# A change to a kernel

A Trainium2 kernel in raw Bass for eight cores. Each change is traced through the code before it is run; then its result is given, and at the end why.

## The inputs

From the reference program:

~~~python
D_MODEL = 2048
BATCH = 8
SEQ = 2048
DEPTH = 4
CHUNK = 64
QBLK = 128
EPS = 1e-6
A_HEADS = 8
A_NOPE = 128
A_ROPE = 64
A_VDIM = 128
A_QLORA = 512
A_KVLORA = 256
ROPE_THETA = 10000.0
B_HEADS = 8
B_HDIM = 128
B_PREV = 8
B_BAND = (B_PREV + 1) * CHUNK
REL_CLIP = 128
SG_WIDTH = D_MODEL
SG_GROUPS = 8
SG_LEN = 128
A_WIDTH = A_HEADS * A_VDIM
B_WIDTH = B_HEADS * B_HDIM
AB_WIDTH = A_WIDTH + B_WIDTH
AB_IN = A_QLORA + A_KVLORA + A_ROPE + 3 * B_WIDTH + AB_WIDTH
N_EVEN = (DEPTH + 1) // 2
N_ODD = DEPTH // 2
kernel_name = "hybrid_mla_bandattn_gmlp_sandwich_adaln"
def setup_inputs(seed: int = 0) -> dict:
    key = jax.random.key(seed)
    ks = jax.random.split(key, 20)
    f32 = jnp.float32
    nrm = lambda k, shp, s: jax.random.normal(k, shp, f32) * s
    return {
        "x": nrm(ks[0], (BATCH, SEQ, D_MODEL), 1.0),
        "c": nrm(ks[1], (BATCH, D_MODEL), 1.0),
        "w_mod": nrm(ks[2], (DEPTH, D_MODEL, 3 * D_MODEL), 0.5 * D_MODEL ** -0.5),
        "b_mod": nrm(ks[3], (DEPTH, 3 * D_MODEL), 0.01),
        "g_pre": 1.0 + nrm(ks[4], (DEPTH, D_MODEL), 0.05),
        "g_post": 1.0 + nrm(ks[5], (DEPTH, D_MODEL), 0.05),
        "ab_w_in": nrm(ks[6], (N_EVEN, D_MODEL, AB_IN), D_MODEL ** -0.5),
        "a_g_q": 1.0 + nrm(ks[7], (N_EVEN, A_QLORA), 0.05),
        "a_w_uq": nrm(ks[8], (N_EVEN, A_QLORA, A_HEADS * (A_NOPE + A_ROPE)), A_QLORA ** -0.5),
        "a_g_kv": 1.0 + nrm(ks[9], (N_EVEN, A_KVLORA), 0.05),
        "a_w_ukv": nrm(ks[10], (N_EVEN, A_KVLORA, A_HEADS * (A_NOPE + A_VDIM)), A_KVLORA ** -0.5),
        "b_rel_bias": nrm(ks[11], (N_EVEN, B_HEADS, 2 * REL_CLIP + 1), 0.5),
        "ab_w_out": nrm(ks[12], (N_EVEN, AB_WIDTH, D_MODEL), AB_WIDTH ** -0.5),
        "sg_w_in": nrm(ks[13], (N_ODD, D_MODEL, 3 * SG_WIDTH), D_MODEL ** -0.5),
        "sg_ln_g": 1.0 + nrm(ks[14], (N_ODD, SG_WIDTH), 0.05),
        "sg_ln_b": nrm(ks[15], (N_ODD, SG_WIDTH), 0.01),
        "sg_w_s": nrm(ks[16], (N_ODD, SG_GROUPS, SG_LEN, SG_LEN), 0.5 * SG_LEN ** -0.5),
        "sg_b_s": 1.0 + nrm(ks[17], (N_ODD, SG_GROUPS, SG_LEN), 0.05),
        "sg_w_out": nrm(ks[18], (N_ODD, SG_WIDTH, D_MODEL), SG_WIDTH ** -0.5),
    }
~~~

## The kernel

This version passes the check below. Parts that the changes do not touch are left out, as marked.

~~~python
import numpy as np
from contextlib import ExitStack
import concourse.bass as bass
import concourse.mybir as mybir
from concourse.bass_utils import run_bass_kernel_spmd
F32 = mybir.dt.float32
BF16 = mybir.dt.bfloat16
AF = mybir.ActivationFunctionType
ALU = mybir.AluOpType
S = 2048
D = 2048
DEPTH = 4
EPS = 1e-6
# ... lines 14 to 24 stand in the diff
        self.w = {}
        self.r = {}
        self.pr = {}
        self.ow = (None, 0)
        self.closed = False
# ... lines 30 to 33 left out
class Prog:
    NS = 16
    def __init__(self, nc, es):
        self.nc = nc
        self.sem = {e: es.enter_context(nc.semaphore("s_" + e)) for e in CE}
# ... lines 39 to 54 left out
    def _publish(self, r, w, wp, key, val):
# ... lines 56 to 64 left out
        for t in wp:
# ... lines 66 to 70 left out
            else:
                if t.w.get(key, 0) < val:
                    t.w[key] = val
# ... lines 74 to 79 stand in the diff
            if xs:
                mine = [t for t in (*w, *wp) if t.psum]
# ... lines 82 to 84 left out
                for t in xs:
                    for d_ in (t.w, t.r, t.pr):
                        for k, v in d_.items():
                            if k != eng and waits.get(k, 0) < v:
                                waits[k] = v
                own = waits.get(eng)
# ... lines 91 to 104 left out
        for t in wp:
            _merge(waits, t.r)
            if not t.closed:
                _merge(waits, t.pr)
        if eng == "pe":
            waits.pop("pe", None)
        elif xs:
# ... lines 112 to 123 left out
            else:
                waits.pop(eng, None)
        if dma:
# ... lines 127 to 130 left out
            if self.dval[q][slot] > 0:
                waits[key] = max(waits.get(key, 0), self.dval[q][slot])
            self.dval[q][slot] += 16
            self._publish(r, w, wp, key, self.dval[q][slot])
            inc = (self.dsem[q][slot], 16)
# ... lines 136 to 157 left out
        self.stream[eng].append((waits, fn, inc))
    def emit(self, eng, e):
        seen = {}
        for waits, fn, inc in self.stream[eng]:
            for k, v in waits.items():
# ... lines 163 to 166 left out
            if fn is not None:
                ins = fn(e)
                if inc is not None:
                    ins.then_inc(inc[0], inc[1])
def build(depth=DEPTH):
    Tok.ALL = []
    nc = bass.Bass("TRN2", target_bir_lowering=False)
    def din(name, shape, dt=F32):
        return nc.dram_tensor(name, list(shape), dt, kind="ExternalInput").ap()
# ... lines 176 to 179 left out
    w_mod = din("w_mod", [4, D, 6144])
    b_mod = din("b_mod", [4, 6144])
    g_pre = din("g_pre", [4, D])
    g_post = din("g_post", [4, D])
    ab_w_in = din("ab_w_in", [2, D, 5952])
    a_g_q = din("a_g_q", [2, 512])
    a_w_uq = din("a_w_uq", [2, 512, 1536])
    a_g_kv = din("a_g_kv", [2, 256])
    a_w_ukv = din("a_w_ukv", [2, 256, 2048])
# ... lines 189 to 200 left out
    XS = [dscr("XA", [S, D], F32), dscr("XB", [S, D], F32)]
    MODROW = dscr("MODROW", [4, 3, D], F32)
    VR = dscr("VR", [S, D], F32)
    es = ExitStack()
# ... lines 205 to 218 stand in the diff
        ccol_t = sb("ccol_t", [128, 16], F32)
        P = Prog(nc, es)
# ... lines 221 to 226 stand in the diff
        st_t = [Tok("st%d" % i) for i in range(8)]
        st2_t = [Tok("st2_%d" % i) for i in range(16)]
        X_t = {id(XS[0]): [Tok("XA%d" % i) for i in range(16)], id(XS[1]): [Tok("XB%d" % i) for i in range(16)],
               id(out): [Tok("out%d" % i) for i in range(16)], id(x_in): [Tok("xin%d" % i) for i in range(16)]}
        MR_t = [[Tok("MR%d_%d" % (l, k)) for k in range(3)] for l in range(4)]
        VR_t = [Tok("VR%d" % i) for i in range(16)]
        def gt(r, ks, ts_):
# ... lines 234 to 244 stand in the diff
            return Wb(a, n).bitcast(F32)
        def WT(a, n):
            return Wt[a:a + n]
        def bank(b):
            return PS[:, b * 512:(b + 1) * 512]
        def mm(o, lhsT, rhs, start, stop, r, w, sig, skip=False):
            if skip:
                P.op("pe", lambda e: e.matmul(o, lhsT, rhs, start=start, stop=stop, skip_group_check=True), r=r, w=w, sig=sig)
            else:
                P.op("pe", lambda e: e.matmul(o, lhsT, rhs, start=start, stop=stop), r=r, w=w, sig=sig)
        def act(o, i, func, r, w=(), wp=(), bias=None, scale=None, accum=None):
            kw = {}
            if bias is not None:
                kw["bias"] = bias
            if scale is not None:
                kw["scale"] = scale
            if accum is not None:
                kw["accum_out"] = accum
            P.op("act", lambda e: e.activation(out=o, in_=i, func=func, **kw), r=r, w=w, wp=wp)
# ... lines 264 to 268 left out
        def stt(eng, o, i0, sc, i1, op0, op1, r, w=(), wp=()):
            P.op(eng, lambda e: e.scalar_tensor_tensor(o, i0, sc, i1, op0, op1), r=r, w=w, wp=wp)
        def tt(eng, o, i0, i1, op, r, w=(), wp=()):
            P.op(eng, lambda e: e.tensor_tensor(o, i0, i1, op), r=r, w=w, wp=wp)
        def cp(eng, o, i, r, w=(), wp=()):
            P.op(eng, lambda e: e.tensor_copy(o, i), r=r, w=w, wp=wp)
        def recip(o, i, r, w=(), wp=()):
            P.op("dve", lambda e: e.reciprocal(o, i), r=r, w=w, wp=wp)
        def mset(eng, o, val, w=(), wp=()):
            P.op(eng, lambda e: e.memset(o, val), w=w, wp=wp)
        def dma(q, o, i, r=(), w=(), wp=()):
            P.op(q, lambda e: e.dma_start(out=o, in_=i), r=r, w=w, wp=wp, dma=True)
        def dmaT(o, i, r=(), w=(), wp=()):
            P.op("sp", lambda e: e.dma_start_transpose(out=o, in_=i), r=r, w=w, wp=wp, dma=True)
# ... lines 283 to 291 left out
        def tile(t):
            return slice(t * 128, (t + 1) * 128)
        def rstd_of(c, s_, n, k=0):
# ... lines 295 to 299 left out
        def strip_rows(v):
            return v.rearrange("(j c) -> j c", c=512).unsqueeze(1).to_broadcast([4, 32, 512])
# ... lines 302 to 327 stand in the diff
            dma("sp", ccol_t[:], ccol[:, :], wp=[c_t])
# ... lines 329 to 335 stand in the diff
        def xbuf(t):
# ... lines 337 to 344 left out
        def h_scale(x, xt, ht, htt):
            c, s_ = newst()
            act(ht, x, AF.Square, r=xt, w=s_ + htt, accum=st[:, c:c + 1])
            rs = rstd_of(c, s_, D)
            stt("dve", x, x, rs, Rf(A_KB, 8), ALU.mult, ALU.mult, r=xt + s_ + RT(A_KB, 8), w=xt)
# ... lines 350 to 356 stand in the diff
            def chain_a(t):
                bs = 4 * (t % 2)
                ps = PS[:, bs * 512:(bs + 4) * 512]
                pt = PS_t[bs:bs + 4]
                x, xt = xbuf(t)
                c, s_ = newst()
# ... lines 363 to 366 left out
                dma("sp", Xnext[tile(t), :], x, r=xt, w=[X_t[id(Xnext)][t]])
# ... lines 368 to 376 left out
            if not last:
                load_ab(l + 1)
# ... lines 379 to 388 stand in the diff
                        loadx(t + 3)
                else:
                    if t >= 1:
                        chain_b(t - 1)
                        if t + 2 < 16:
# ... lines 394 to 399 stand in the diff
        def load_lowrank_rest(i):
            wload(Wb(0, 10).rearrange("p (k c) -> p k c", c=320), ab_w_in[i, :, 512:832], WT(0, 10))
# ... lines 402 to 404 left out
        def cq_tile(t, hr, yr, wcq, wcqt, late=None):
# ... lines 406 to 422 left out
        def ckv_pass(hr, yr):
# ... lines 424 to 472 left out
            for t in range(16):
                ckv(t)
                qr(t)
                if t % 4 == 3:
# ... lines 477 to 480 left out
                    sv, svt = stage(8, t)
                    put(sv, svt, 0, Y[:, 8, cols], w=gt(yr, [8], ts4))
                    put(sv, svt, 1, Rb(24, 4)[:, cols], w=RT(24 + t // 4, 1))
                    put(sv, svt, 2, Y[:, 10, cols], w=gt(yr, [10], ts4))
                    put(sv, svt, 3, Y[:, 11, cols], w=gt(yr, [11], ts4))
# ... lines 486 to 492 stand in the diff
            ROPE_C = [3, 5, 7, 9]
# ... lines 494 to 505 left out
            def ldtb(m):
                a = 24 + 2 * (m % 2)
# ... lines 508 to 522 stand in the diff
                else:
                    cp("dve", o, bank(b)[:, cols], r=[PS_t[b]], w=w)
            def group(items, done):
                st_ = {}
                fs = []
                def mk(k, f):
# ... lines 529 to 535 stand in the diff
                            fb["busy"] = None
                    return run
                for k, (f, c) in enumerate(items):
                    fs.append((mk(k, f), c))
                return fs
            def proj(nkc, wv, wt, rhs, tg, done):
                def one(kc):
                    def f(b, last):
                        rv, rt = rhs(kc, tg)
                        mm(bank(b), wv[:, kc, :], rv, kc == 0, last, r=wt + rt, w=[PS_t[b]], sig=last)
                    return f
                return group([(one(kc), 1.0) for kc in range(nkc)], done)
# ... lines 548 to 555 left out
            def tgs(tg):
                return slice(tg * 512, (tg + 1) * 512)
# ... lines 558 to 582 stand in the diff
                    wa = 16 + 8 * (n % 2)
                    if which == "q":
                        wv, wt, nkc, rhs = Wb(wa + 4, 1).rearrange("p (k c) -> p k c", c=128), WT(wa + 4, 1), 4, rhs_cq
                    else:
                        wv, wt, nkc, rhs = Wb(wa + 5, 1).rearrange("p (k c) -> p k c", c=256)[:, :, 0:128], WT(wa + 5, 1), 2, rhs_ckv
                else:
                    wa = 4 * (n % 2) + (0 if which == "q" else 8)
                    wv, wt, nkc, rhs = Wb(wa, 4).rearrange("p (k c) -> p k c", c=128), WT(wa, 4), 16, rhs_h
                eng = "dve"
                def done(b):
                    evac(eng, Rb(a, 4)[:, tgs(tg)], b, slice(0, 512), RT(a + tg, 1))
                return proj(nkc, wv, wt, rhs, tg, done)
            def va_fill(n, tg):
# ... lines 596 to 599 left out
                for j in range(4):
                    for kc in range(2):
                        def f(b, last, j=j, kc=kc):
                            t = 4 * tg + j
                            if kc == 0:
                                lv, lt = Y[:, 8, tile(t)], gt(yr, [8], [t])
                            else:
                                lv, lt = Rb(24, 4)[:, tile(t)], RT(24 + tg, 1)
# ... lines 608 to 614 stand in the diff
                items = []
                for j in range(2):
                    for kc in range(16):
                        def f(b, last, j=j, kc=kc):
                            t = 2 * t2 + j
                            mm(bank(b)[:, j * 256:(j + 1) * 256], H[:, kc, tile(t)], wv[:, kc, :], kc == 0, kc == 15,
                               r=gt(hr, [kc], [t]) + WT(24, 8), w=[PS_t[b]], sig=last)
                        items.append((f, 0.55))
# ... lines 623 to 671 stand in the diff
                    a = 8 * (k % 2)
                    return Wb(a, 8), WT(a, 8)
                return RG[yr][:, 12 * 2048:14 * 2048], gt(yr, [12, 13], T16)
            def m_load():
                k = mstate["load"]
                mstate["load"] += 1
                buf, toks = mbuf(k)
                mod_load(*mq[k], buf, toks)
            def m_mm():
                k = mstate["mm"]
                mstate["mm"] += 1
# ... lines 683 to 689 stand in the diff
                    for kt in range(4 * g + 4):
# ... lines 691 to 697 stand in the diff
                        if u < 4:
                            tiles.append((t_, 0, 128 * (u + 1), u))
# ... lines 700 to 702 left out
            jobs = []
# ... lines 704 to 708 left out
            def ptb(k):
                a = 28 + k % 8
# ... lines 711 to 717 stand in the diff
                qa, ka = qbuf(n), kbuf(n)
                q_, k_ = Rb(qa, 4), Rb(ka, 4)
                if n < 8:
                    rc = ROPE_C[n // 2]
                    kc = 10 + n % 2
# ... lines 723 to 727 left out
                else:
# ... lines 729 to 734 left out
                    elif kind == 3:
                        tt("dve", bank(b)[:, 0:128], bank(b)[:, 0:128], tb[:, 256:384], ALU.add, r=RT(a, 2), w=[PS_t[b]])
                    act(pt[:, c0:c1], ps, AF.Exp, r=[PS_t[b]], w=ptt, scale=128.0 ** -0.5)
# ... lines 738 to 763 stand in the diff
                if n < 6 and n_a:
                    if min(n_a, (n * 40 + hj) * n_a // 230) > mstate["mm"]:
# ... lines 766 to 776 left out
            ldw(1)
# ... lines 778 to 786 stand in the diff
            cur[0] = -1
            nj = len(jobs)
            n_head = [40] * 8 + [28] * 8
            for x in range(nj + LA):
                if x < nj:
                    n = jobs[x][0]
# ... lines 793 to 798 stand in the diff
                            ldw(n + 2)
# ... lines 800 to 803 left out
                        if n + 1 < 8:
# ... lines 805 to 810 stand in the diff
                    hj += 1
                    poll(n, hj)
                    while fl and em < tot * hj / n_head[n]:
# ... lines 814 to 825 stand in the diff
        def odd_layer(i, l, hr, mods, next_wcq):
            yr = 1 - hr
            H, Y = G[hr], G[yr]
# ... lines 829 to 841 left out
            def tmpb():
# ... lines 843 to 858 stand in the diff
                    for j in range(8):
                        fc = half * 8 + j
# ... lines 861 to 872 left out
                dma("sp", VR[tile(t), cg * 512:(cg + 1) * 512], s_, r=stt_, wp=[VR_t[t]])
# ... lines 874 to 884 left out
            def v_load(t):
                a = 8 + 8 * (t % 2)
                dma("sp", Rf(a, 8), VR[tile(t), :], r=[VR_t[t]], w=RT(a, 8))
            def v_norm(t):
                a = 8 + 8 * (t % 2)
                va = 24 + 4 * (t % 2)
                act(Rb(va, 4), Rf(a, 8), AF.Identity, r=RT(a, 8) + [st2_t[t]], w=RT(va, 4), bias=st2[:, 2 * t + 1:2 * t + 2], scale=st2[:, 2 * t:2 * t + 1])
# ... lines 892 to 969 left out
            for p in range(12):
# ... lines 971 to 976 left out
                steps = 16 if p < 4 else 8
# ... lines 978 to 984 stand in the diff
                        todo -= 1
                        if todo == 0 and p < 11:
# ... lines 987 to 1008 stand in the diff
                            unit(2 * pr + s // 4, s % 4)
# ... lines 1010 to 1045 left out
                dma("sp", x, x_in[tile(t), :], r=[X_t[id(x_in)][t]], w=xt)
# ... lines 1047 to 1084 left out
        def whole():
# ... lines 1086 to 1088 left out
            for l in range(depth):
# ... lines 1090 to 1093 left out
                if l % 2 == 0:
# ... lines 1095 to 1101 left out
                    if l:
                        late = []
                        for t in range(16):
                            cq_tile(t, hr, yr, G[yr][:, :, 1536:2048], lambda kc: gt(yr, [kc], range(12, 16)), late)
                        for f in late:
# ... lines 1107 to 1117 stand in the diff
                    if not last:
# ... lines 1119 to 1123 left out
                    def wo(cg, n):
# ... lines 1125 to 1131 stand in the diff
                Xcur = Xnext
        whole()
        fin_ = {}
        for t in X_t[id(out)]:
            _merge(fin_, t.w)
        P.stream["sp"].append((fin_, None, None))
        with nc.Block() as block:
            @block.tensor
            def _(e):
# ... lines 1141 to 1160 left out
        return np.ascontiguousarray(np.asarray(v, dtype=f).reshape(-1, 128).T)
    def cols(m):
        return np.ascontiguousarray(np.concatenate([col(m[l]) for l in range(m.shape[0])], axis=1))
# ... lines 1164 to 1166 left out
    idx = np.minimum(cc - kk + 128, 256)
# ... lines 1168 to 1174 left out
    half = 32
    freqs = (10000.0 ** (-np.arange(half, dtype=f) / f(half))).astype(f)
    ang = (np.arange(S, dtype=f)[:, None] * freqs[None, :]).astype(f)
    co, si = np.cos(ang).astype(f), np.sin(ang).astype(f)
    def tiles(m):
        return np.ascontiguousarray(m.reshape(16, 128, 64).transpose(1, 0, 2).reshape(128, 1024), dtype=f)
# ... lines 1181 to 1193 left out
def kernel(**inputs):
# ... lines 1195 to 1200 left out
    for b in range(8):
# ... lines 1202 to 1204 left out
        else:
            m["x"] = np.ascontiguousarray(inputs["x"][b], dtype=np.float32)
            m["ccol"] = np.ascontiguousarray(np.asarray(inputs["c"][b], dtype=np.float32).reshape(-1, 128).T)
        in_maps.append(m)
    res = run_bass_kernel_spmd(nc, in_maps, core_ids=list(range(8)))
    return np.stack([np.asarray(r["out"]) for r in res.results], axis=0).astype(np.float32)
~~~

## The check

Each version is built for the chip and then run in the instruction-level simulator with its race detector on. The run must end, and the outputs must be finite and agree with the reference within bounds. A version can fail by a data race, a semaphore race, a deadlock, NaN or inf, wrong values, a read of memory that it has not written, or a refusal by the build. The simulator fills memory that was never written with NaN and refuses most reads of bytes that still belong to an earlier tile.

## Change 1, to the kernel above

~~~diff
--- before.py
+++ after.py
@@ -14,11 +14,12 @@
 NEG = -30000.0
 CE = ("pe", "act", "dve", "pool")
 class Tok:
-    __slots__ = ("name", "w", "r", "closed", "pr", "psum", "ow")
+    __slots__ = ("name", "w", "r", "closed", "pr", "psum", "ow", "al")
     ALL = []
     def __init__(self, name, psum=False):
         self.name = name
         self.psum = psum
+        self.al = ()
         self.reset()
         Tok.ALL.append(self)
     def reset(self):
@@ -74,6 +75,9 @@
     def op(self, eng, fn, r=(), w=(), wp=(), sig=True, dma=False):
         self.nops += 1
         waits = {}
+        r = [u for t in r for u in (t, *t.al)]
+        w = [u for t in w for u in (t, *t.al)]
+        wp = [u for t in wp for u in (t, *t.al)]
         mine = ()
         if eng != "pe":
             xs = [t for t in (*r, *w, *wp) if t.psum]
@@ -205,14 +209,13 @@
     with es:
         def sb(name, shape, dt):
             return es.enter_context(nc.sbuf_tensor(name, list(shape), dt))
-        RG = [sb("RG0", [128, 32768], BF16), sb("RG1", [128, 32768], BF16)]
-        G = [RG[r][:].rearrange("p (k t) -> p k t", t=2048) for r in range(2)]
+        RG = [sb("RG0", [128, 32800], BF16), sb("RG1", [128, 32800], BF16)]
+        G = [RG[r][:, 0:32768].rearrange("p (k t) -> p k t", t=2048) for r in range(2)]
         W = sb("W", [128, 16384], BF16)
-        R = sb("R", [128, 11 * 2048], BF16)
+        R = sb("R", [128, 11 * 2048 + 32], BF16)
         PS = es.enter_context(nc.psum_tensor("PS", [128, 4096], F32))
         csrep = sb("csrep", [128, 512], BF16)
         acc = sb("acc", [128, 512], F32)
-        ones = sb("ones", [128, 128], BF16)
         st = sb("st", [128, 64], F32)
         st2 = sb("st2", [128, 32], F32)
         crep_t = sb("crep_t", [128, 16], F32)
@@ -221,6 +224,8 @@
         GT = [[[Tok("G%d_%d_%d" % (r, k, t)) for t in range(16)] for k in range(16)] for r in range(2)]
         Wt = [Tok("W%d" % i) for i in range(32)]
         Rt = [Tok("R%d" % i) for i in range(44)]
+        V_t = [Tok("V%d" % i) for i in range(8)]
+        GX_t = [Tok("GX%d" % i) for i in range(2)]
         PS_t = [Tok("PS%d" % i, psum=True) for i in range(8)]
         c_t = Tok("consts")
         acc_t = Tok("acc")
@@ -234,11 +239,19 @@
             return [GT[r][k][t] for k in ks for t in ts_]
         T16 = range(16)
         def Rb(a, n):
-            return R[:, a * 512:(a + n) * 512]
+            x = 32 if a >= 24 else 0
+            assert a >= 24 or a + n <= 24
+            return R[:, a * 512 + x:(a + n) * 512 + x]
         def Rf(a, n):
             return Rb(a, n).bitcast(F32)
         def RT(a, n):
-            return Rt[a:a + n]
+            ks = []
+            for k in range(a, a + n):
+                if 16 <= k < 24:
+                    ks += V_t[(k - 16) * 1024 // 1032:((k - 15) * 1024 - 1) // 1032 + 1]
+                else:
+                    ks.append(Rt[k])
+            return list(dict.fromkeys(ks))
         def Wb(a, n):
             return W[:, a * 512:(a + n) * 512]
         def Wf(a, n):
@@ -302,26 +315,33 @@
         def mod_load(l, k, s, buf, toks):
             wload(buf.rearrange("p (k c) -> p k c", c=2048), w_mod[l, s * 256:(s + 1) * 256, k * 2048:(k + 1) * 2048], toks)
         def mod_mm(l, k, s, buf, toks, b, gtile, gtoks):
-            if s == 0:
+            if gtile is None and s == 0:
                 dma("sp", acc[:], strip_rows(b_mod[l, k * 2048:(k + 1) * 2048]), w=[acc_t])
-            if s == 5:
-                if k == 1:
-                    dma("sp", gtile, strip_rows(g_pre[l]), w=gtoks)
-                elif k == 2:
-                    dma("sp", gtile, strip_rows(g_post[l]), w=gtoks)
+            if gtile is not None and s == 3:
+                dma("sp", gtile, strip_rows(b_mod[l, k * 2048:(k + 1) * 2048]), w=gtoks)
             bv = buf.rearrange("p (k c) -> p k c", c=2048)
             for q in range(2):
                 kc = 2 * s + q
                 for j in range(4):
                     mm(bank(b)[32 * j:32 * j + 32, :], csrep[:, kc * 32:kc * 32 + 32], bv[:, q, j * 512:(j + 1) * 512], q == 0, q == 1,
                        r=toks + [c_t], w=[PS_t[b]], sig=(q == 1))
-            tt("dve", acc[:], acc[:], bank(b), ALU.add, r=[PS_t[b], acc_t], w=[acc_t])
+            if gtile is not None and s == 0:
+                cp("dve", acc[:], bank(b), r=[PS_t[b]], w=[acc_t])
+            else:
+                tt("dve", acc[:], acc[:], bank(b), ALU.add, r=[PS_t[b], acc_t], w=[acc_t])
+            if gtile is not None and s == 5:
+                tt("dve", acc[:], acc[:], gtile, ALU.add, r=[acc_t] + gtoks, w=[acc_t])
+                if k:
+                    dma("sp", gtile, strip_rows(g_pre[l] if k == 1 else g_post[l]), w=gtoks)
             if s == 7:
+                res, rest = (acc[:], [acc_t]) if gtile is None else (gtile, gtoks)
                 if k == 1:
-                    stt("dve", acc[:], acc[:], 1.0, gtile, ALU.add, ALU.mult, r=[acc_t] + gtoks, w=[acc_t])
+                    stt("dve", gtile, acc[:], 1.0, gtile, ALU.add, ALU.mult, r=[acc_t] + gtoks, w=gtoks)
                 elif k == 2:
-                    tt("dve", acc[:], acc[:], gtile, ALU.mult, r=[acc_t] + gtoks, w=[acc_t])
-                dma("sp", MODROW[l, k].rearrange("(j c) -> j c", c=512), acc[0:128:32, :], r=[acc_t], w=[MR_t[l][k]])
+                    tt("dve", gtile, acc[:], gtile, ALU.mult, r=[acc_t] + gtoks, w=gtoks)
+                elif gtile is not None:
+                    cp("dve", gtile, acc[:], r=[acc_t], w=gtoks)
+                dma("sp", MODROW[l, k].rearrange("(j c) -> j c", c=512), res[0:128:32, :], r=rest, w=[MR_t[l][k]])
         def rep_row(v):
             return v.unsqueeze(0).to_broadcast([128, v.shape[0]])
         def consts():
@@ -329,7 +349,6 @@
             dma("sp", crep_t[:], crep[:, :], wp=[c_t])
             act(ccol_t[:], ccol_t[:], AF.Silu, r=[c_t], w=[c_t])
             cp("dve", csrep[:].rearrange("p (k c) -> p k c", c=32), ccol_t[:].unsqueeze(2).to_broadcast([128, 16, 32]), r=[c_t], w=[c_t])
-            mset("dve", ones[:], 1.0, wp=[c_t])
         A_KB, B_KB = 8, 16
         XB_ = [("R", 24), ("R", 32), ("W", 16)]
         HT_ = [("R", 40), ("W", 24)]
@@ -350,7 +369,7 @@
         def h_shift(x, xt, ht, htt, hr, t):
             tt("dve", ht, x, Rf(B_KB, 8), ALU.add, r=xt + RT(B_KB, 8), w=htt)
             dmaT(G[hr][:, :, tile(t)], ht, r=htt, w=gt(hr, T16, [t]))
-        def boundary(l, yr, ychunk, wout, corder, Xcur, Xnext, last):
+        def boundary(l, yr, wout, corder, Xcur, Xnext, last, begun=None):
             def loadx(t):
                 x, xt = xbuf(t)
                 dma("sp", x, Xcur[tile(t), :], r=[X_t[id(Xcur)][t]], w=xt)
@@ -379,10 +398,8 @@
             for t in range(16):
                 bs = 4 * (t % 2)
                 for cg in corder:
-                    for n in range(16):
-                        wv, wt = wout(cg, n)
-                        mm(bank(bs + cg), G[yr][:, ychunk(n), tile(t)], wv, n == 0, n == 15,
-                           r=[GT[yr][ychunk(n)][t]] + wt, w=[PS_t[bs + cg]], sig=(n == 15))
+                    for n in range(begun.get(cg, 0) if begun and t == 0 else 0, 16):
+                        out_mm(yr, wout, t, cg, n)
                 chain_a(t)
                 if last:
                     if t + 3 < 16:
@@ -394,6 +411,10 @@
                             loadx(t + 2)
             if not last:
                 chain_b(15)
+        def out_mm(yr, wout, t, cg, n):
+            b = 4 * (t % 2) + cg
+            wv, wt = wout(cg, n)
+            mm(bank(b), G[yr][:, n, tile(t)], wv, n == 0, n == 15, r=[GT[yr][n][t]] + wt, w=[PS_t[b]], sig=(n == 15))
         def load_lowrank_rows(i):
             dma("sp", Wf(28, 2), rep_row(a_g_q[i]), w=WT(28, 2))
             dma("sp", Wf(30, 1), rep_row(a_g_kv[i]), w=WT(30, 1))
@@ -486,7 +507,7 @@
                     sv, svt = stage(16, t)
                     for j in range(4):
                         put(sv, svt, j, Y[:, 3 + 2 * j, cols], w=gt(yr, [3 + 2 * j], ts4))
-        def even_layer(i, l, hr, mods, lowrank):
+        def even_layer(i, l, hr, mods, lowrank, wout):
             yr = 1 - hr
             H, Y = G[hr], G[yr]
             w_in = ab_w_in[i]
@@ -508,15 +529,28 @@
                 v = Rf(a, 2)[:, 0:384]
                 dma("sp", v, tb43[i, m], w=RT(a, 2))
                 ts("dve", v, v, crep_t[:, i * 8 + m:i * 8 + m + 1], 128.0 ** 0.5, ALU.subtract, ALU.mult, r=RT(a, 2) + [c_t], w=RT(a, 2))
-            fb = {"busy": None, "last": 7}
+            SB, FB, OB = 2, 0, 5
+            fb = {"busy": None, "last": 1}
+            gk = {"k": 0}
+            later = []
+            def flush(pred):
+                k = 0
+                while k < len(later):
+                    if pred(later[k]):
+                        later.pop(k)[2]()
+                    else:
+                        k += 1
             def falloc():
-                b = 13 - fb["last"]
+                b = (fb["last"] + 1) % 2
                 if fb["busy"] == b:
-                    b = 13 - b
+                    b = (b + 1) % 2
                 fb["last"] = b
-                return b
-            REC, MTM = (40, 2), (42, 2)
-            gk = {"k": 0}
+                flush(lambda e: e[1] == FB + b)
+                return FB + b
+            def tick():
+                for e in later:
+                    e[0] -= 1
+                flush(lambda e: e[0] <= 0)
             def evac(eng, o, b, cols, w):
                 if eng == "act":
                     act(o, bank(b)[:, cols], AF.Copy, r=[PS_t[b]], w=w)
@@ -529,7 +563,7 @@
                     def run():
                         if k == 0:
                             st_["b"] = falloc()
-                            fb["busy"] = st_["b"]
+                            fb["busy"] = st_["b"] - FB
                         f(st_["b"], k == len(items) - 1)
                         if k == len(items) - 1:
                             done(st_["b"])
@@ -558,25 +592,39 @@
             def gate_fill(n, tg):
                 a = 16 + 8 * (n % 2) if n < 8 else 16 + 4 * (n % 2)
                 wv = Wb(a, 4).rearrange("p (k c) -> p k c", c=128)
+                items = []
+                for j in range(4):
+                    for kc in range(16):
+                        def f(b, last, t=4 * tg + j, j=j, kc=kc):
+                            mm(bank(b)[:, j * 128:(j + 1) * 128], H[:, kc, tile(t)], wv[:, kc, :], kc == 0, kc == 15,
+                               r=gt(hr, [kc], [t]) + WT(a, 4), w=[PS_t[b]], sig=last)
+                        items.append((f, 0.26))
                 def done(b):
-                    a = 36 + 2 * (gk["k"] % 2)
+                    ta = 36 + 2 * (gk["k"] % 2)
                     gk["k"] += 1
-                    th, tht = Rf(a, 2), RT(a, 2)
-                    act(th, bank(b), AF.Exp, r=[PS_t[b]], w=tht, scale=-1.0)
-                    act(th, th, AF.Ln, r=tht, w=tht, bias=1.0)
-                    act(th, th, AF.Exp, r=tht, w=tht, scale=-1.0)
-                    tt("dve", Y[:, n, tgs(tg)], th, bank(b), ALU.mult, r=[PS_t[b]] + tht, w=gt(yr, [n], range(4 * tg, 4 * tg + 4)))
-                return proj(16, wv, WT(a, 4), rhs_h, tg, done)
+                    th, tht = Rf(ta, 2), RT(ta, 2)
+                    act(th, bank(b), AF.Tanh, r=[PS_t[b]], w=tht, scale=0.5)
+                    later.append([6, b, lambda: stt("dve", Y[:, n, tgs(tg)], th, 1.0, bank(b), ALU.add, ALU.mult, r=[PS_t[b]] + tht,
+                                                    w=gt(yr, [n], range(4 * tg, 4 * tg + 4)))])
+                return group(items, done)
             def qbuf(n):
                 return 4 * (n % 2)
             def kbuf(n):
                 return 8 + 4 * (n % 2)
             def vbuf(n):
+                p = n % 2
                 if n >= 8 and (n - 8) % 4 < 2:
-                    ch = 14 + n % 2
-                    return Y[:, ch, :].rearrange("p (t d) -> p t d", d=128), lambda t: gt(yr, [ch], [t])
-                a = 16 + 4 * (n % 2)
-                return Rb(a, 4).rearrange("p (t d) -> p t d", d=128), lambda t: RT(a + t // 4, 1)
+                    c0 = 14 * 2048 + 2064 * p
+                    lin = gt(yr, [14, 15], T16) + [GX_t[yr]]
+                    def vt(t):
+                        o = 2064 * p + 129 * t
+                        return lin[o // 128:(o + 128) // 128 + 1]
+                    return RG[yr][:, c0:c0 + 2064].rearrange("p (t d) -> p t d", d=129), vt
+                c0 = 8192 + 2064 * p
+                return R[:, c0:c0 + 2064].rearrange("p (t d) -> p t d", d=129), lambda t: [V_t[4 * p + t // 4]]
+            def twos(n):
+                vv, vt = vbuf(n)
+                mset("dve", vv[:, :, 128:129], 2.0, w=list(dict.fromkeys(x for t in T16 for x in vt(t))))
             def qk_fill(n, which, tg):
                 a = qbuf(n) if which == "q" else kbuf(n)
                 if n < 8:
@@ -608,7 +656,7 @@
                             mm(bank(b)[:, j * 128:(j + 1) * 128], lv, wv[:, kc, :], kc == 0, kc == 1, r=lt + WT(wa + 5, 1), w=[PS_t[b]], sig=last)
                         items.append((f, 0.35))
                 def done(b):
-                    evac("dve", vv[:, 4 * tg:4 * tg + 4, :], b, slice(0, 512), [x for j in range(4) for x in vt(4 * tg + j)])
+                    cp("dve", vv[:, 4 * tg:4 * tg + 4, 0:128], bank(b).rearrange("p (t d) -> p t d", d=128), r=[PS_t[b]], wp=[V_t[4 * (n % 2) + tg]])
                 return group(items, done)
             def vb_fill(p, t2):
                 wv = Wb(24, 8).rearrange("p (k c) -> p k c", c=256)
@@ -623,49 +671,53 @@
                 def done(b):
                     for x in range(2):
                         vv, vt = vbuf(8 + 2 * p + x)
-                        o = vv[:, 2 * t2:2 * t2 + 2, :]
+                        o = vv[:, 2 * t2:2 * t2 + 2, 0:128]
                         i_ = bank(b).rearrange("p (j x d) -> p j x d", x=2, d=128)[:, :, x, :]
-                        w = vt(2 * t2) + vt(2 * t2 + 1)
+                        w = list(dict.fromkeys(vt(2 * t2) + vt(2 * t2 + 1)))
                         if x == 0:
-                            act(o, i_, AF.Copy, r=[PS_t[b]], w=w)
+                            act(o, i_, AF.Copy, r=[PS_t[b]], wp=w)
                         else:
-                            cp("dve", o, i_, r=[PS_t[b]], w=w)
+                            cp("dve", o, i_, r=[PS_t[b]], wp=w)
                 return group(items, done)
             def fill_a(n):
                 fs = []
+                if n == 0:
+                    for tg in range(4):
+                        fs += gate_fill(n, tg)
+                    for tg in range(4):
+                        fs += qk_fill(n, "q", tg) + qk_fill(n, "k", tg) + va_fill(n, tg)
+                    return fs
                 for tg in range(4):
-                    fs += qk_fill(n, "q", tg)
-                for tg in range(4):
-                    fs += qk_fill(n, "k", tg)
-                for tg in range(4):
-                    fs += va_fill(n, tg)
-                for tg in range(4):
-                    fs += gate_fill(n, tg)
+                    fs += qk_fill(n, "q", tg) + gate_fill(n, tg) + qk_fill(n, "k", tg) + va_fill(n, tg)
                 return fs
             def fill_b(n):
                 m = n - 8
                 fs = []
+                if n == 8:
+                    fs.append((lambda: (twos(8), twos(9)), 0.0))
                 if m % 2 == 1:
                     for t2 in range(4, 8):
                         fs += vb_fill(m // 2, t2)
-                if n == 15:
-                    for tg in range(4):
-                        fs += qk_fill(n, "q", tg) + qk_fill(n, "k", tg) + gate_fill(n, tg)
-                        fs.append((lambda tg=tg: load_wout(tg), 0.0))
-                    return fs
                 for tg in range(4):
                     fs += qk_fill(n, "q", tg) + qk_fill(n, "k", tg)
-                if m % 2 == 0:
-                    for t2 in range(0, 4):
-                        fs += vb_fill(m // 2, t2)
-                for tg in range(4):
+                    if m % 2 == 0:
+                        fs += vb_fill(m // 2, tg)
                     fs += gate_fill(n, tg)
+                    if n == 15:
+                        fs.append((lambda tg=tg: load_wout(tg), 0.0))
+                return fs
+            def fill_out():
+                fs = []
+                for cg in range(2):
+                    for nn in range(15):
+                        fs.append((lambda cg=cg, nn=nn: out_mm(yr, wout, 0, cg, nn), 1.0))
                 return fs
             def load_wout(cg):
                 wload(H[:, :, tgs(cg)], ab_w_out[i, :, tgs(cg)], gt(hr, T16, range(4 * cg, 4 * cg + 4)))
             mq = list(mods)
             mstate = {"load": 0, "mm": 0}
             n_a = max(0, len(mq) - 8)
+            assert all(e[1] for e in mq[:n_a]) and not any(e[1] for e in mq[n_a:])
             cur = [-1]
             def mbuf(k):
                 if k < n_a:
@@ -683,7 +735,10 @@
                 buf, toks = mbuf(k)
                 assert k >= n_a or cur[0] < 6
                 b = falloc()
-                mod_mm(*mq[k], buf, toks, b, Wf(30, 2), WT(30, 2))
+                if mq[k][1]:
+                    mod_mm(*mq[k], buf, toks, b, Wf(30, 2), WT(30, 2))
+                else:
+                    mod_mm(*mq[k], buf, toks, b, None, None)
             def head_tiles(n, g):
                 tiles = []
                 if n < 8:
@@ -691,7 +746,7 @@
                         c0 = 0 if kt < 4 * g else (kt - 4 * g) * 128
                         tiles.append((kt, c0, 512, "d" if kt >= 4 * g else ""))
                 else:
-                    for u in [4, 5, 6, 7, 3, 0, 1, 2]:
+                    for u in [4, 3, 5, 6, 7, 2, 1, 0] if g else [4, 5, 6, 7]:
                         t_ = 4 * g - 4 + u
                         if t_ < 0:
                             continue
@@ -711,7 +766,7 @@
                 return Rb(a, 1), RT(a, 1)
             def s_stage(x):
                 n, g, idx, nt, (kt, c0, c1, kind) = jobs[x]
-                b = x % 3
+                b = SB + x % 3
                 pt, ptt = ptb(x)
                 ps = bank(b)[:, c0:c1]
                 qs = slice(g * 512 + c0, g * 512 + c1)
@@ -738,26 +793,42 @@
                     if kind < 4:
                         mset("dve", pt[0:64, c1 - 64:c1], 0.0, w=ptt)
             fins = []
+            qlast = {}
+            for n, g, idx, nt, (kt, c0, c1, kind) in jobs:
+                for j in range(c0 // 128, c1 // 128):
+                    qlast[n, g, j] = idx
+            def obank(n, g, pr):
+                k = pr if n < 8 or g == 0 else 1 - pr
+                return OB + (2 * (4 * n + g) + k) % 3
             def pv_stage(x):
                 n, g, idx, nt, (kt, c0, c1, kind) = jobs[x]
-                ob = 3 + g % 2
                 pt, ptt = ptb(x)
                 vv, vt = vbuf(n)
-                mm(bank(ob)[:, c0:c1], vv[:, kt, :], pt[:, c0:c1], idx == 0, idx == nt - 1, r=vt(kt) + ptt, w=[PS_t[ob]], sig=True)
-                for y in ([] if idx < 2 else [x - 2, x - 1, x] if idx == 2 else [x]):
-                    _, _, idy, _, (_, d0, d1, _) = jobs[y]
-                    pj, pjt = ptb(y)
-                    mm(bank(5)[:, d0:d1], ones[:], pj[:, d0:d1], idy == 0, idy == nt - 1, r=pjt + [c_t], w=[PS_t[5]], sig=True)
-                if idx == nt - 1:
-                    fins.append((x + 1, n, g, ob))
-            def fin(n, g, ob):
-                rec, rt = Rf(*REC), RT(*REC)
-                m_, mt = Rf(*MTM), RT(*MTM)
-                act(rec, bank(5), AF.Ln, r=[PS_t[5]], w=rt)
-                act(rec, rec, AF.Exp, r=rt, w=rt, scale=-1.0)
-                yt = gt(yr, [n], range(4 * g, 4 * g + 4))
-                tt("dve", m_, rec, Y[:, n, tgs(g)], ALU.mult, r=rt + yt, w=mt)
-                tt("dve", Y[:, n, tgs(g)], bank(ob), m_, ALU.mult, r=[PS_t[ob]] + mt, w=yt)
+                for j in range(c0 // 128, c1 // 128):
+                    b = obank(n, g, j // 2)
+                    o = bank(b)[:, (j % 2) * 129:(j % 2) * 129 + 129]
+                    last = idx == qlast[n, g, j]
+                    mm(o, pt[:, j * 128:(j + 1) * 128], vv[:, kt, :], idx == 0 and j % 2 == 0, last, r=vt(kt) + ptt, w=[PS_t[b]],
+                       sig=last or j == c1 // 128 - 1, skip=True)
+                    if last:
+                        if idx == max(qlast[n, g, j], qlast[n, g, j ^ 1]) and (j % 2 == 1 or qlast[n, g, j ^ 1] < idx):
+                            fins.append((x + 1, n, g, j // 2))
+            def fin(n, g, pr):
+                b = obank(n, g, pr)
+                ov = bank(b)[:, 0:258].rearrange("p (j d) -> p j d", d=129)
+                k = (2 * (4 * n + g) + pr) % 8
+                rec, rt = st2[:, 2 * k:2 * k + 2], [st2_t[k]]
+                sa = 40 + (4 * n + g) % 4
+                sv, svt = Rb(sa, 1), RT(sa, 1)
+                recip(rec, ov[:, :, 128], r=[PS_t[b]], w=rt)
+                for j in range(2):
+                    t = 4 * g + 2 * pr + j
+                    stt("dve", sv[:, (2 * pr + j) * 128:(2 * pr + j + 1) * 128], ov[:, j, 0:128], rec[:, j:j + 1], Y[:, n, tile(t)], ALU.mult, ALU.mult,
+                        r=[PS_t[b], GT[yr][n][t]] + rt, wp=svt)
+                if (n, g) in half:
+                    dmaT(Y[:, n, tgs(g)].rearrange("p (t d) -> p t d", d=128), sv, r=svt, w=gt(yr, [n], range(4 * g, 4 * g + 4)))
+                half.add((n, g))
+            half = set()
             def poll(n, hj):
                 if fb["busy"] is not None:
                     return
@@ -778,9 +849,13 @@
             lowrank()
             for k in range(min(2, n_a)):
                 m_load()
+            twos(0)
+            twos(1)
             for f, c in fill_a(0):
                 f()
-            LA = 3
+                tick()
+            flush(lambda e: True)
+            LA = 4
             fl = []
             tot = em = 0.0
             hj = 0
@@ -793,6 +868,7 @@
                     if n != cur[0]:
                         while fl:
                             fl.pop(0)[0]()
+                            tick()
                         cur[0] = n
                         hj = 0
                         if n + 2 < 16:
@@ -805,6 +881,9 @@
                             fl = fill_a(n + 1)
                         elif n + 1 < 16:
                             fl = fill_b(n + 1)
+                        else:
+                            flush(lambda e: True)
+                            fl = fill_out()
                         tot = sum(c for _, c in fl)
                         em = 0.0
                     s_stage(x)
@@ -814,12 +893,16 @@
                         f, c = fl.pop(0)
                         f()
                         em += c
+                        tick()
                         poll(n, hj)
                 if x >= LA:
                     pv_stage(x - LA)
                     while fins and (fins[0][0] <= x - LA or x == nj + LA - 1):
                         fin(*fins.pop(0)[1:])
             assert mstate["mm"] == len(mq)
+            while fl:
+                fl.pop(0)[0]()
+            return {0: 15, 1: 15}
         def wv_load(i, cg):
             a = 16 * (cg % 2)
             wload(Wb(a, 16).rearrange("p (k c) -> p k c", c=512), sg_w_in[i, :, 2048 + cg * 512:2048 + (cg + 1) * 512], WT(a, 16))
@@ -843,16 +926,19 @@
                 k = 2 * (tk["tmp"] % 3)
                 tk["tmp"] += 1
                 return Rf(k, 2), RT(k, 2)
-            def setup():
+            def setup(part):
+                bsr, bsrt = Rf(8, 4), RT(8, 4)
+                on, ont = Rb(24, 1)[:, 0:128], RT(24, 1)
+                if part:
+                    return setup2(bsr, bsrt, on, ont)
                 dma("sp", lng, lng_col[:, i * 16:(i + 1) * 16], w=lt)
                 dma("sp", lnb, lnb_col[:, i * 16:(i + 1) * 16], wp=lt)
                 dma("pool", raw, sg_w_s[i].rearrange("g i j -> i g j"), w=rawt)
                 mset("dve", raw[0:64, :, 64:128], 0.0, wp=rawt)
                 dmaT(wsT, Rb(42, 2), r=rawt, w=wst)
-                bsr, bsrt = Rf(8, 4), RT(8, 4)
                 dma("sp", bsr, rep_row(sg_b_s[i]), w=bsrt)
-                on, ont = Rb(24, 1)[:, 0:128], RT(24, 1)
                 mset("dve", on, 1.0, w=ont)
+            def setup2(bsr, bsrt, on, ont):
                 for half in range(2):
                     b = nb()
                     mm(bank(b), on, Rb(40, 2)[:, half * 512:(half + 1) * 512], True, True, r=ont + wst, w=[PS_t[b]], sig=True)
@@ -978,7 +1064,7 @@
                 todo = nm
                 for s in range(steps):
                     fr = s / steps
-                    if todo and fr >= (0.3, 0.45, 0.6)[nm - todo]:
+                    if todo and fr >= ((0.3, 0.45, 0.6) if p else (0.5, 0.65))[nm - todo]:
                         m_mm()
                         if nm == 3 and todo == 3:
                             m_load(p)
@@ -987,22 +1073,18 @@
                             next_weights(p)
                     if p < 4:
                         v_tile(p, s)
-                        if p == 0 and s == 12:
-                            setup()
+                        if p == 0 and s in (6, 15):
+                            setup(s == 15)
                         if p == 3:
                             if s == 2:
                                 v_load(0)
                                 v_load(1)
-                            if s == 6:
-                                v_norm(0)
-                            if s >= 7 and s % 2 == 1 and state["mix"] < 16:
-                                t = state["mix"]
-                                if t + 1 < 16:
-                                    v_norm(t + 1)
-                                mix(t)
-                                if t + 2 < 16:
-                                    v_load(t + 2)
-                                state["mix"] += 1
+                            if s >= 7 and s % 2 == 1:
+                                v_norm((s - 7) // 2)
+                                if s >= 9:
+                                    mix((s - 9) // 2)
+                                    v_load((s - 9) // 2 + 2)
+                                    state["mix"] += 1
                     else:
                         pr = p - 4
                         if pr < 7:
@@ -1107,11 +1189,12 @@
                             f()
                         dma("sp", Rf(0, 4), ropec[:, :], w=RT(0, 4))
                         dma("sp", Rf(4, 4), ropes[:, :], w=RT(4, 4))
-                    even_layer(i, l, hr, mods, lambda: ckv_pass(hr, yr))
+                    def wo(cg, n):
+                        return G[hr][:, n, cg * 512:(cg + 1) * 512], gt(hr, [n], range(4 * cg, 4 * cg + 4))
+                    begun = even_layer(i, l, hr, mods, lambda: ckv_pass(hr, yr), wo)
                     if not last:
                         wv_load(i, 0)
-                    boundary(l, yr, lambda n: n, lambda cg, n: (G[hr][:, n, cg * 512:(cg + 1) * 512], gt(hr, [n], range(4 * cg, 4 * cg + 4))),
-                             (0, 1, 2, 3), Xcur, Xnext, last)
+                    boundary(l, yr, wo, (0, 1, 2, 3), Xcur, Xnext, last, begun)
                 else:
                     mods = [] if last else [(l + 1, k, s) for k in (1, 0, 2) for s in range(8)]
                     nw = None
@@ -1125,7 +1208,7 @@
                         if cg < 3:
                             return G[hr][:, n, cg * 512:(cg + 1) * 512], gt(hr, [n], range(4 * cg, 4 * cg + 4))
                         return Wb(n, 1), WT(n, 1)
-                    boundary(l, yr, lambda n: n, wo, (3, 0, 1, 2), Xcur, Xnext, last)
+                    boundary(l, yr, wo, (3, 0, 1, 2), Xcur, Xnext, last)
                     if not last:
                         load_lowrank_rest(i + 1)
                 hr = yr
~~~

### Trace

1. Hunks in order.
   - `Tok` gets `al = ()`, and `op` expands r/w/wp by it.
   - RG tensors grow by 32 columns and R by 32. `ones` is removed. `V_t` and `GX_t` are added. `Rb` shifts slots 24 and up by 32, and `RT` maps slots 16–23 to `V_t`.
   - `mod_mm` loads its bias at s == 3 into `gtile` and keeps its result there.
   - `boundary` takes `begun`; `out_mm` is added.
   - In the even layer, fill banks are 0–1, score banks 2–4 and output banks 5–7. The gate is token-major with Tanh and a deferred product. V rows are 129 wide, with a column of 2.0. PV is transposed, `fin` is rewritten, and `LA` becomes 4.
   - In the odd layer, `setup` is split, the p = 0 thresholds move, and the mix pipeline starts two steps later.

2. Space and `al`. RG adds 2 × 64 B per partition and R adds 64 B; `ones` frees 256 B, so the total falls. No printed line sets `al` to anything but `()`, so that expansion adds nothing.

3. R map. V for parity p starts at element 8192 + 2064p and ends at 12320; slot 24 starts at 24·512 + 32 = 12320, so they do not overlap. `V_t[i]` covers 516 elements = 1032 B = four rows of 129, which matches `V_t[4 * p + t // 4]`. Slot 17 covers bytes 1024–2047 and gets V_t[0] and V_t[1], as it should. The assert rejects a range crossing slot 24; the printed ranges (16,8), (8,8), (24,4), (40,2) do not cross it. Callers in omitted lines cannot be checked.

4. Y chunks 14–15 as V. With p = 1, t = 15, o = 2064 + 1935 = 3999, so tokens 31 to 4127//128 = 32 are taken; `lin` has 33 entries, the last being `GX_t`. Head 13's V starts at chunk 15, element 16. Can gate 14, emitted while head 13 runs, destroy it? It writes only chunk 14, which held head 12's V. Gate 15 is emitted during head 14, after head 13's `s_stage` and nearly all its PV. The last four PVs trail by `LA`, but they are emitted by head 14's fourth job, whereas `fill_b(15)` places vb, q and k before its first gate. That gate's tokens carry any reads, so program order holds.

5. Who writes the 2.0 column? `twos(0)` and `twos(1)` run before `fill_a(0)`; `twos(8)` and `twos(9)` are the first item of `fill_b(8)`. V evacuations write `0:128` only, so the column survives to heads 12 and 13. Heads 10, 11, 14 and 15 use R, whose column dates from `twos(0/1)`. Both are redone in every even layer.

   Does a `wp` copy wait for earlier users? It merges `t.r` and, when not closed, `t.pr`; `_publish` is partly omitted. The memset and copy columns are disjoint. The existing pair `dma("pool", raw, ..., w=rawt)` then `mset(..., wp=rawt)` overlaps and needs a full write to order later partial ones, which supports the same use here without showing the omitted code.

6. PV accumulation. Output is pt[:, 128 queries] as lhsT with V rows as rhs, `[128,129]`, two results per bank (258 fp32 of 512). `start` is set only for idx == 0 and even j. The Trainium skill's PSUM page states that a first matmul clears bits over the whole bank, on the quadrants it writes, and that a later non-first matmul overwrites where the bit is clear. Thus j = 1 must follow j = 0, and the even half must be touched at idx 0.
   - A heads: kt = 0 gives c0 = 0, all four j.
   - B heads: u = 4 comes first. Its range line is omitted, but the diagonal tile covers the full 512 in a band of this form.
   
   The odd half therefore overwrites cleanly, and no second start falls in the bank while it is live.

7. Completion, B with g > 0, order 4,3,5,6,7,2,1,0: u = 7 ends j3 at idx 4, u = 2 ends j2 at 5, u = 1 ends j1 at 6, u = 0 ends j0 at 7. Pair 1 finishes at 5 and pair 0 at 7, hence `k = 1 - pr`. For g = 0, pair 0 finishes at idx 1 and pair 1 at 3. For A heads the diagonal tiles end pair 0 first.

   Bank rotation: group G uses 2G and 2G+1 mod 3; the next uses 2G+2 and 2G+3 ≡ 2G. Bank 2G was finished at least two jobs earlier and its `fin` is emitted one job after that, so before reuse. The other pair's `fin` comes after next-group idx 0, which does not write its bank. Closed by `fins.append((x + 1, ...))`.

8. `fin`. The reciprocal reads PSUM columns 128 and 257 into st2. The product has one PSUM tensor, one SBUF tensor and a `[128,1]` scalar, legal for VectorE. Gate value is (tanh(x/2)+1)·x = 2·silu(x); the denominator is 2·sum, so the twos cancel. `dmaT` turns sv[token, t·128+d] into Y[d, t, token], the same form as `h_shift`. All `dmaT` calls issue from SP, so no second transposing stream appears. Four sv slots at 40–43 rotate, with `wp` waiting for the transpose's read; pt uses 28–35 and th 36–39.

9. Deferred gate. Could a fill bank be reused before the product is emitted? `falloc` runs `flush(lambda e: e[1] == FB + b)` first. Head 0 flushes all; head 15 flushes before `fill_out`. Otherwise a last gate needs only tg = 3, and the next head's fills flush it long before `fin(n,3,...)`. th alternates two buffers 64 matmuls apart or more.

10. `fill_out` opens banks 0 and 1 for n = 0–14 at t = 0. Could a mod matmul take those banks? The last eight mods use chunks 12–13, which head 12's gate overwrites during head 11, so they must be finished earlier. Y tile 0 of head 14 is finished by `fin(14,0,...)` during head 14. Weights for cg 0–1 are loaded in `fill_b(15)` after each tg's last H use. Boundary resumes at n = 15 with `stop`, and the leftovers are popped first.

11. Fill order. The vb groups stay first for odd m: 70 of about 265 cost units finish near job 8 of 28, while tile 8 is first used at job 12. Rope chunks 3, 5, 7, 9 are gated only after the heads using them. Gate-first in head 0 writes chunk 0, not a rope chunk.

12. `mod_mm`. Bias into gtile at 3, added at 5, gain loaded after that read, used at 7: tokens order each. The new s = 0 copy defines acc. k = 0 in even layers has `None`, with bias directly in acc. The assert fixes that order. In odd layers gtile is live for longer (s 3–7, k = 0 also); its placement is omitted.

13. Odd layer. s = 7 norms 0; s = 9 norms 1, mixes 0, loads 2; s = 15 norms 4, mixes 3, loads 5. The exit state is mix = 4, norm through 4, load through 5: the old invariant shifted by one (5, 5, 6). The remaining mixes lie in omitted lines. `on` and bsr now live from s = 6 to 15, and no printed write touches slots 8–11 or 24 then. The two thresholds for p = 0 suffice if nm is 2 there, which 24 mods in 12 passes suggest.

14. Weighing: no printed line yields a fault. The riskiest new access is the two-result PSUM bank, closed by `idx == 0 and j % 2 == 0` and full first coverage. Residual doubt lies in omitted odd-layer buffers and partial-write bookkeeping. The forecast is a pass.

Verdict before the run: it passes the check (chance of passing: 73 in 100).

### Result

The version passed the check. It also gave the right result on a Trainium2 chip.

## Why change 1 passed

A near version failed with a data race:

~~~text
PsumBankConflict: PSUM bank conflict (core 0): DVE READ(PS) and the earlier PE WRITE(PS) both use PSUM bank 6, partitions 0-31, and nothing orders them: the earlier instruction is PE instruction #1082 and engine DVE is only synchronized with PE instructions through #1065.
Prior Instruction I-1271 :  PE Matmult out=[dt.float32@PS_set+3330:[[4096, 128], [1, 129]]] in=[dt.bfloat16@R_set+8321:[[22560, 128], [1, 129]], dt.bfloat16@R_set+15136:[[22560, 128], [1, 128]]] start_tensor_calc=False stop_tensor_calc=False tile_size=(128, 128) tile_position=(0, 0) 
[cut]
~~~

From that version to this one (the hunks that bear on the fault; 8 others are left out):

~~~diff
--- before.py
+++ after.py
@@ -230,7 +228,4 @@
         GX_t = [Tok("GX%d" % i) for i in range(2)]
         PS_t = [Tok("PS%d" % i, psum=True) for i in range(8)]
-        O_t = [Tok("O%d" % i, psum=True) for i in range(6)]
-        PS_t[6].al = tuple(O_t[0:3])
-        PS_t[7].al = tuple(O_t[3:6])
         c_t = Tok("consts")
         acc_t = Tok("acc")
@@ -803,8 +798,7 @@
                 for j in range(c0 // 128, c1 // 128):
                     qlast[n, g, j] = idx
-            def slot(n, g, j):
-                k = j if n < 8 or g == 0 else 3 - j
-                s_ = (4 * (4 * n + g) + k) % 6
-                return PS[:, (6 + s_ // 3) * 512 + (s_ % 3) * 129:(6 + s_ // 3) * 512 + (s_ % 3) * 129 + 129], O_t[s_]
+            def obank(n, g, pr):
+                k = pr if n < 8 or g == 0 else 1 - pr
+                return OB + (2 * (4 * n + g) + k) % 3
             def pv_stage(x):
                 n, g, idx, nt, (kt, c0, c1, kind) = jobs[x]
@@ -812,23 +806,28 @@
                 vv, vt = vbuf(n)
                 for j in range(c0 // 128, c1 // 128):
-                    o, ot = slot(n, g, j)
+                    b = obank(n, g, j // 2)
+                    o = bank(b)[:, (j % 2) * 129:(j % 2) * 129 + 129]
                     last = idx == qlast[n, g, j]
-                    mm(o, pt[:, j * 128:(j + 1) * 128], vv[:, kt, :], idx == 0, last, r=vt(kt) + ptt, w=[ot],
+                    mm(o, pt[:, j * 128:(j + 1) * 128], vv[:, kt, :], idx == 0 and j % 2 == 0, last, r=vt(kt) + ptt, w=[PS_t[b]],
                        sig=last or j == c1 // 128 - 1, skip=True)
                     if last:
-                        fins.append((x + 1, n, g, j))
-            def fin(n, g, j):
-                o, ot = slot(n, g, j)
-                k = (4 * (4 * n + g) + j) % 16
-                rec, rt = st2[:, k:k + 1], [st2_t[k]]
+                        if idx == max(qlast[n, g, j], qlast[n, g, j ^ 1]) and (j % 2 == 1 or qlast[n, g, j ^ 1] < idx):
+                            fins.append((x + 1, n, g, j // 2))
+            def fin(n, g, pr):
+                b = obank(n, g, pr)
+                ov = bank(b)[:, 0:258].rearrange("p (j d) -> p j d", d=129)
+                k = (2 * (4 * n + g) + pr) % 8
+                rec, rt = st2[:, 2 * k:2 * k + 2], [st2_t[k]]
                 sa = 40 + (4 * n + g) % 4
                 sv, svt = Rb(sa, 1), RT(sa, 1)
-                recip(rec, o[:, 128:129], r=[ot], w=rt)
-                stt("dve", sv[:, j * 128:(j + 1) * 128], o[:, 0:128], rec, Y[:, n, tile(4 * g + j)], ALU.mult, ALU.mult,
-                    r=[ot, GT[yr][n][4 * g + j]] + rt, wp=svt)
-                nfin[n, g] = nfin.get((n, g), 0) + 1
-                if nfin[n, g] == 4:
+                recip(rec, ov[:, :, 128], r=[PS_t[b]], w=rt)
+                for j in range(2):
+                    t = 4 * g + 2 * pr + j
+                    stt("dve", sv[:, (2 * pr + j) * 128:(2 * pr + j + 1) * 128], ov[:, j, 0:128], rec[:, j:j + 1], Y[:, n, tile(t)], ALU.mult, ALU.mult,
+                        r=[PS_t[b], GT[yr][n][t]] + rt, wp=svt)
+                if (n, g) in half:
                     dmaT(Y[:, n, tgs(g)].rearrange("p (t d) -> p t d", d=128), sv, r=svt, w=gt(yr, [n], range(4 * g, 4 * g + 4)))
-            nfin = {}
+                half.add((n, g))
+            half = set()
             def poll(n, hj):
                 if fb["busy"] is not None:
~~~

The easiest place to break was two token-major results sharing one PSUM bank. The passing version gives each pair of results one bank and one token: `return OB + (2 * (4 * n + g) + k) % 3` with `w=[PS_t[b]]`, and `fin` runs only once both halves are complete (`idx == max(qlast[n, g, j], qlast[n, g, j ^ 1])`). So every VectorE read in `fin` is ordered with every matmul into that bank, in both directions.

The near version gave each 129-column result its own token (`w=[ot]`), three to a bank, and called `fin` per result. Its message names bank 6: a DVE read, and PE instruction #1082 writing 129 columns at +3330, which is 6·512 + 258, the third slot. DVE was synchronized only through #1065. The reader was therefore likely `recip` or `stt` on another slot of bank 6; different tokens gave no wait. The rule, in the message and on the Trainium skill's PSUM page, is that two engines must be ordered per bank and quadrant, not per address.

The start flag changed too: the near version set it on every result (`idx == 0`), this one only on the even half (`idx == 0 and j % 2 == 0`). On the PSUM page a start clears the whole bank's bits on the quadrants it writes, so a second start there could undo a live sum. That effect is not shown by the message.

The trace in hindsight. The forecast was right. Steps 6 and 7 decided it: two results per bank, one start per bank, and `fin` only after both halves. They rested the order on emission; the token `w=[PS_t[b]]` that turns it into waits was left unquoted.

Step 4 says "The last four PVs trail by `LA`, but they are emitted by head 14's fourth job". In the loop, `fl` is drained after `s_stage(x)` and before `pv_stage(x - LA)`. `LA` is 4, so head 13's last PV comes in the pass of head 14's fourth job, after that pass's fills. By then about 38 of 265 cost units (4 of 28 jobs) are emitted, all of them vb, so no gate of head 15 precedes it; the claim holds.

Steps 3, 5, 6, 12 and 13 leaned on left-out lines: omitted callers, `_publish`, the u range, gtile's placement, the remaining mixes and nm. The pass settles these for the simulator; the reported correct chip result supports them there.

To carry over. When several results are packed into one PSUM bank, check that the dependency token and the moment of evacuation cover the bank rather than the result, and, where their sums are live at the same time, that in any one quadrant of the bank no matmul after the first carries the start flag.
